# A change to a kernel

A Trainium2 kernel in raw Bass. Each change is traced through the code before it is run; then its result is given, and at the end why.

## The inputs

From the reference program:

~~~python
D_MODEL = 1024
BATCH = 1
SEQ = 256
DEPTH = 1
GRID_W = 64
MEM_LEN = 256
MEM_HEADS = 4
MEM_HEAD_DIM = 128
HEAD_DIM = 64
NA_HEADS = 8
NA_WIN_ROWS = 8
NA_WIN_COLS = 16
DIL_GROUPS = ((128, 1), (512, 4), (2048, 16))
DIL_HEADS_PER_GROUP = 4
DIL_HEADS = DIL_HEADS_PER_GROUP * len(DIL_GROUPS)
DIL_BLOCK = 128
T5_BUCKETS = 32
T5_MAX_DIST = 1024
N_EXPERTS = 32
TOP_K = 4
D_FF = D_MODEL
SWIGLU_ALPHA = 1.702
SWIGLU_LIMIT = 7.0
MOE_BLOCK = 128
RMS_EPS = 1e-6
NEG_INF = -1e30
N_BRANCH = 3
WIDTH_A = NA_HEADS * HEAD_DIM
WIDTH_B = DIL_HEADS * HEAD_DIM
WIDTH_B_OUT = DIL_HEADS_PER_GROUP * HEAD_DIM
WIDTH_C = MEM_HEADS * MEM_HEAD_DIM
IN_COLS = 3 * WIDTH_A + 3 * WIDTH_B + WIDTH_C + N_BRANCH * D_MODEL
kernel_name = "hybrid_gated_na_dilated_mem_moe_encoder"
_drawn_inputs = setup_inputs
def setup_inputs(seed: int = 0) -> dict:
    key = jax.random.key(seed)
    ks = jax.random.split(key, 24)
    f32 = jnp.float32
    nrm = lambda k, shape, s: jax.random.normal(k, shape, f32) * s
    L = DEPTH
    return {
        "x": nrm(ks[0], (BATCH, SEQ, D_MODEL), 1.0),
        "mem": nrm(ks[1], (BATCH, MEM_LEN, D_MODEL), 1.0),
        "attn_norm_g": 1.0 + nrm(ks[2], (L, D_MODEL), 0.02),
        "mem_norm_g": 1.0 + nrm(ks[3], (L, D_MODEL), 0.02),
        "w_in": nrm(ks[4], (L, D_MODEL, IN_COLS), D_MODEL ** -0.5),
        "w_mem_kv": nrm(ks[5], (L, D_MODEL, 2 * WIDTH_C), D_MODEL ** -0.5),
        "na_rpb": nrm(ks[6], (L, NA_HEADS, 2 * NA_WIN_ROWS - 1, 2 * NA_WIN_COLS - 1), 0.2),
        "t5_rel_bias": nrm(ks[7], (T5_BUCKETS, DIL_HEADS), 0.2),
        "w_branch_a": nrm(ks[8], (L, WIDTH_A, D_MODEL), WIDTH_A ** -0.5),
        "w_branch_b": nrm(ks[9], (L, WIDTH_B_OUT, D_MODEL), WIDTH_B_OUT ** -0.5),
        "w_branch_c": nrm(ks[10], (L, WIDTH_C, D_MODEL), WIDTH_C ** -0.5),
        "w_out": nrm(ks[11], (L, D_MODEL, D_MODEL), D_MODEL ** -0.5),
        "ffn_norm_g": 1.0 + nrm(ks[12], (L, D_MODEL), 0.02),
        "router_w": nrm(ks[13], (L, D_MODEL, N_EXPERTS), D_MODEL ** -0.5),
        "router_b": nrm(ks[14], (L, N_EXPERTS), 0.01),
        "expert_w_gate_up": nrm(ks[15], (L, N_EXPERTS, D_MODEL, 2 * D_FF), D_MODEL ** -0.5),
        "expert_b_gate_up": nrm(ks[16], (L, N_EXPERTS, 2 * D_FF), 0.02),
        "expert_w_down": nrm(ks[17], (L, N_EXPERTS, D_FF, D_MODEL), D_FF ** -0.5),
        "expert_b_down": nrm(ks[18], (L, N_EXPERTS, D_MODEL), 0.02),
        "final_norm_g": 1.0 + nrm(ks[19], (D_MODEL,), 0.02),
    }
def setup_inputs(seed=0):
    import zlib
    import numpy as np
    out = dict(_drawn_inputs(seed))
    spreads = {}
    factors = {'mem_norm_g': 5.021,
     'expert_b_gate_up': 5.124,
     'expert_b_down': 5.932,
     'final_norm_g': 8.055,
     'na_rpb': 2.867,
     't5_rel_bias': 6.426,
     'router_b': 3.416}
    for name, (base, spread) in spreads.items():
        noise = np.random.default_rng([zlib.crc32(name.encode()), seed]).standard_normal(out[name].shape)
        drawn = base * np.exp(spread * noise) if base else spread * noise
        out[name] = __import__('jax').numpy.asarray(drawn.astype(out[name].dtype))
    for name, factor in factors.items():
        out[name] = (out[name] * factor).astype(out[name].dtype)
    return out
~~~

## The kernel

This version passes the check below. Parts that the changes do not touch are left out, as marked.

~~~python
import math
from contextlib import ExitStack
import numpy as np
import concourse.bass as bass
from concourse import mybir
F32 = mybir.dt.float32
F32R = mybir.dt.float32r
I32 = mybir.dt.int32
ALU = mybir.AluOpType
ACT = mybir.ActivationFunctionType
AX_X = mybir.AxisListType.X
P = 128
D = 1024
KC = D // P
S = 256
T = S // P
MEM = 256
GRID_W, WIN_COLS, WIN_ROWS = 64, 16, 8
NA_HEADS, HD = 8, 64
DIL = (1, 4, 16)
DIL_WINDOW = (128, 512, 2048)
GROUP_HEADS = 4
DIL_HEADS = GROUP_HEADS * len(DIL)
MEM_HEADS, MEM_HD = 4, 128
T5_BUCKETS, T5_MAX_DIST = 32, 1024
EXPERTS, TOP_K = 32, 4
ALPHA, LIMIT, EPS = 1.702, 7.0, 1e-6
NEG = -1e30
# ... lines 29 to 31 left out
BLK = 64
CHUNK = 2048
RING = 20
FRONT_RING = 6
# ... lines 36 to 42 stand in the diff
REL = 2 * S
IMG = 3 * P
SLOTS_W = 256
FRONT = ([("mem", i) for i in range(4)] + [("in", i) for i in (15, 16)] + [("in", i) for i in range(15)]
# ... lines 47 to 50 left out
NF = len(FRONT)
OUT0 = NF - 4
# ... lines 53 to 56 left out
assert all(FRONT[i + 1] == (FRONT[i][0], FRONT[i][1] + 1) for i in WIDE_FIRST)
PLAIN = [sum(not kind.startswith("branch") for kind, _ in FRONT[:i]) for i in range(NF + 1)]
# ... lines 59 to 61 left out
OUTPUT_OF = [0, 1, 2, 3, 4, 5, 6, 6, 6, 7, 7, 7]
LAST_OF_B = (8, 11)
TURN_LAG, PV_LAG = 3, 4
STEP_AFTER = {6: 0, 7: 1, 10: 2, 11: 3, 12: 4, 13: 5, 18: 6, 19: 7, 20: 8, 22: 9, 23: 10, 24: 11, 27: 12, 28: 13, 29: 14,
# ... lines 66 to 74 stand in the diff
Q_SCALE = {0: HD ** -0.5, 1: HD ** -0.5, 6: HD ** -0.5, 7: HD ** -0.5, 8: HD ** -0.5,
           15: MEM_HD ** -0.5, 16: MEM_HD ** -0.5}
GATE_BRANCH = {**{i: (1, i - 17) for i in range(17, 21)}, **{i: (0, i - 25) for i in range(25, 29)},
# ... lines 78 to 95 left out
WEIGHT_PAIRS = ([(0, j) for j in range(0, KC, 2)]
# ... lines 97 to 101 left out
def build(nc, t):
# ... lines 103 to 111 left out
    with ExitStack() as ctx:
# ... lines 113 to 117 left out
        earlier = sb("earlier", [P, P])
        ones = sb("ones", [P, P])
        na_mask = sb("na_mask", [P, GRID_W])
# ... lines 121 to 124 left out
        xn = sb("x_normed", [P, T, D])
        hHL = sb("h_T_parts", [P, 2, KC, S], F32R)
        h_at = nc.sbuf_base - 2 * KC * S * 4
        rw = sb("router_w_sb", [P, KC, EXPERTS])
        rb = sb("router_b_sb", [P, EXPERTS])
        stack4 = sb("stack4", [P, EXPERTS])
        pick_raw = sb("pick_raw", [P, 2, EXPERTS + 1])
# ... lines 132 to 140 left out
        FRONT0, MOE0 = FRONT_SLOT * CHUNK, RING * CHUNK
        arena = nc.alloc_sbuf_tensor_at("arena", [P, FRONT0 + FRONT_WORK], F32, offset=base)
        ring = arena[:, 0:RING * CHUNK].rearrange("p (r c) -> p r c", r=RING)
        def split_at(name, at, *dims):
            return nc.alloc_sbuf_tensor_at(name, [P, *dims], F32R, offset=base + 4 * at)
        def area(off, *dims):
            n = int(np.prod(dims))
            assert off + n <= FRONT0 + FRONT_WORK
            flat = arena[:, off:off + n]
            if len(dims) == 2:
                return flat.rearrange("p (a b) -> p a b", a=dims[0])
            if len(dims) == 3:
                return flat.rearrange("p (a b c) -> p a b c", a=dims[0], b=dims[1])
            if len(dims) == 4:
                return flat.rearrange("p (a b c d) -> p a b c d", a=dims[0], b=dims[1], c=dims[2])
            return flat
        pT = area(FRONT0, 2, 2, 2, S)
        image = area(FRONT0 + 2048, IMAGES, 2, IMG)
        v = area(FRONT0 + 4352, T, 1280)
# ... lines 160 to 178 stand in the diff
        place = [MOE0]
        def moe(*dims):
            at = place[0]
            place[0] += int(np.prod(dims))
# ... lines 183 to 196 stand in the diff
        logits, top8, replaced = moe(T, 40), moe(T, 8), moe(T, 40)
        mask, neg_top = moe(T, EXPERTS), moe(T)
        prob, prob_m, w_sum, w_inv, w_sel = moe(T, EXPERTS), moe(T, EXPERTS), moe(T), moe(T), moe(T, EXPERTS)
        keys = moe(T, EXPERTS + 4)
        okeys = moe(T, EXPERTS)
        count, extra, ends = moe(EXPERTS), moe(EXPERTS), moe(EXPERTS)
# ... lines 203 to 209 stand in the diff
        first_in, t5_in_done, consts_in = sem("first_in"), sem("t5_in_done"), sem("consts_in")
        mem_in = [sem(f"mem_in{i}") for i in range(T)]
        x_in = sem("x_in")
        t5_saved = sem("t5_saved")
        image_in = [sem(f"image_in{i}") for i in range(IMAGES)]
        iota_in, b_dn_in, final_g_in = sem("iota_in"), sem("b_dn_in"), sem("final_g_in")
        branch_evac = sem("branch_evac")
        bias_in, bias_high, bias_ready, pick_ready = sem("bias_in"), sem("bias_high"), sem("bias_ready"), sem("pick_ready")
        out_saved = sem("out_saved")
        chunk_used = sem("chunk_used")
# ... lines 220 to 224 left out
        high_ready, low_ready = sem("high_ready"), sem("low_ready")
        normed = sem("normed")
        turned = sem("turned")
        h_high, h_low = sem("h_high"), sem("h_low")
# ... lines 229 to 236 left out
        merged_ready = sem("merged_ready")
        router_ps, top_ready = sem("router_ps"), sem("top_ready")
        mask_ready, rank_ps, wsel_ready = sem("mask_ready"), sem("rank_ps"), sem("wsel_ready")
        wT_ps, wT_ok = sem("wT_ps"), sem("wT_ok")
# ... lines 241 to 248 left out
        dve_chain = sem("dve_chain")
        eps_ready = sem("eps_ready")
        block = ctx.enter_context(nc.Block())
# ... lines 252 to 258 stand in the diff
            return front_fills(ring_slot(c)) + c // RING + 1
        ALL_CHUNKS = EXPERTS * EXPERT_CHUNKS
        def overflow_fills(j):
            first = j // 2 * 2
            main = sum(ring_slot(c) == ring_slot(first) for c in range(0, ALL_CHUNKS, 2))
            return front_fills(ring_slot(first)) + main + 1
        def bcast(ap, axis, n):
            dims = [list(d) for d in ap.ap]
            return bass.AP(ap.tensor, ap.offset, dims[:axis] + [[0, n]] + dims[axis:])
        def reversed_tiles(ap):
            dims = [list(d) for d in ap.ap]
            step, n = dims[-1]
            return bass.AP(ap.tensor, ap.offset + (P - 1) * step, dims[:-1] + [[P * step, n // P], [-step, P]])
        def output_parts(o):
            b, n = output_blocks(o)
            src = ps[:, 4 + o % 2, 0:n * S]
# ... lines 275 to 280 left out
        def _(sp):
            def load_weights(e, j, r):
                assert j % 2 == 0 and r % 2 == 0
                if j < KC:
                    src = w_gu[bass.ds(e, 1), :, j // 2, :].rearrange("o p c -> (o p) c")
                else:
                    src = w_dn[bass.ds(e, 1), :, (j - KC) // 2, :].rearrange("o p c -> (o p) c")
                sp.dma_start(ring[:, r:r + 2, :].rearrange("p r c -> p (r c)"), src).then_inc(landed[r], 16)
            for tt in range(T):
                sp.dma_start(mem_raw[:, tt, :], t["mem"].rearrange("b (t p) d -> (b p) t d", p=P)[:, tt, :]).then_inc(mem_in[tt], 16)
            sp.dma_start(ident[:], t["ident"]).then_inc(first_in, 16)
            sp.dma_start(g_rows[:], t["g_rows"]).then_inc(first_in, 16)
            for i in range(NF):
                if i == 1:
                    sp.dma_start(x[:], t["x"].rearrange("b (t p) d -> (b p) t d", p=P)).then_inc(x_in, 16)
                    sp.dma_start(t5_in[0:T5_BUCKETS, :], t["t5_rel_bias"]).then_inc(t5_in_done, 16)
                    sp.dma_start(t5_in[T5_BUCKETS:T5_BUCKETS + 3, :], t["group_of_head"]).then_inc(t5_in_done, 16)
                    sp.dma_start(onehot[:], t["bucket_onehot"]).then_inc(t5_in_done, 16)
                if i >= FRONT_RING:
                    sp.wait_ge(chunk_used, i - FRONT_RING + 1)
                kind, n = FRONT[i]
                dst = ring[:, i % FRONT_RING, :]
                if i in WIDE_FIRST or i in WIDE_LAST:
                    late = int(i in WIDE_LAST)
                    first = (n - late) * SLOTS_W
                    src = {"mem": w_mem, "in": w_in}[kind][:, 4 * late:4 * late + 4, first:first + 2 * SLOTS_W]
                    dst = dst.rearrange("p (k c) -> p k c", k=4)
                elif kind in ("mem", "in", "out"):
                    src = {"mem": w_mem, "in": w_in, "out": w_out}[kind][:, :, n * SLOTS_W:(n + 1) * SLOTS_W]
                    dst = dst.rearrange("p (k c) -> p k c", k=KC)
                elif kind == "branch_b":
                    src, dst = w_br[kind], dst.rearrange("p (k c) -> p k c", k=2)
                else:
# ... lines 314 to 325 stand in the diff
                    sp.wait_ge(t5_saved, 16)
                for u in range(2, NU):
                    if i != IMAGE_AFTER[u]:
                        continue
                    if u - 2 >= IMAGES:
                        sp.wait_ge(scores_drained, u - IMAGES + 1)
                    row = image_rows(u)
                    rows, row = (na_rows, row) if row < NA_HEADS else (t5_scratch, row - NA_HEADS)
                    sp.dma_start(image[:, (u - 2) % IMAGES], bass.AP(rows.tensor, row * REL, [[1, P], [REL, 2], [1, IMG]])
                                 ).then_inc(image_in[(u - 2) % IMAGES], 16)
            def load_bias():
                for part in range(2):
                    for h in range(2):
                        row = EXPERTS * (2 * part + h)
                        sp.dma_start(bias_raw[row:row + EXPERTS], b_gu[0].rearrange("e (b h c) -> h e b c", b=2, h=2)[h]
# ... lines 341 to 359 stand in the diff
            with sp.If(0 < n_over):
                sp.dma_start(far_iota, bass.AP(t["iota"].tensor, 0, [[0, P], [1, D]])).then_inc(iota_in, 16)
                with sp.Fori(0, MAX_OVERFLOW) as b:
                    with sp.If(b < n_over):
                        e_b = sp.value_load(ovf[0:1, bass.ds(b, 1)], min_val=0, max_val=EXPERTS - 1)
                        for j in range(0, EXPERT_CHUNKS, 2):
                            sp.wait_ge(chunk_used, b * EXPERT_CHUNKS + (NF + ALL_CHUNKS))
                            load_weights(e_b, j, ring_slot(j))
            for tt in range(T):
                sp.wait_ge(final_ready, 2 * tt + 2)
                sp.dma_start(t["out"].rearrange("b (t p) d -> (b p) t d", p=P)[:, tt, :], final[:, tt, :]).then_inc(out_saved, 16)
# ... lines 371 to 390 stand in the diff
                last = nc.gpsimd.tensor_scalar(xn[:, tt, :], x[:, tt, :], rstd[:, 2, tt:tt + 1], None, ALU.mult)
            last.then_inc(normed, 1)
        @block.tensor
        def _(pe):
            def mm(out, lhsT, rhs, start, stop, **kw):
                return nc.tensor.matmul(out, lhsT, rhs, start=start, stop=stop, **kw)
            def turn(src, m, first_bank):
                pe.wait_ge(normed, m + 1)
                for k in range(KC):
                    for tt in range(T):
                        last = nc.tensor.transpose(ps[:, first_bank + k // 2, (k % 2) * S + tt * P:(k % 2) * S + (tt + 1) * P],
                                                   src[:, tt, k * P:(k + 1) * P], ident[:])
# ... lines 403 to 461 left out
            def turn_x1(s):
                pe.wait_ge(front_evac, PLAIN[OUT0 + s + 1])
# ... lines 464 to 468 left out
            def router_part(s):
                pe.wait_ge(x1T_dve if s % 2 else x1T_act, s // 2 + 1)
                for k in range(2):
                    last = mm(ps[32 * s:32 * s + EXPERTS, 6, 0:S], rw[:, 2 * s + k, :], x1T[:, 2 * s + k, :], k == 0, k == 1)
                return last
            def parts_of_chunk(i, a, k, kc):
                if a == 0 and k % (kc // 2) == 0:
                    pe.wait_ge(high_ready, 2 * i + 1 + k // (kc // 2))
                if a == 2 and k == 0:
                    pe.wait_ge(low_ready, i + 1)
            def turn_merged(q):
                pe.wait_ge(merged_ready, q + 1)
                for k in range(2):
                    for tt in range(T):
                        last = nc.tensor.transpose(ps[:, MERGE_BANK[q], k * S + tt * P:k * S + (tt + 1) * P],
# ... lines 484 to 490 stand in the diff
                            if b == 0:
                                parts_of_chunk(i, a, k, KC)
                                if turn_no is not None and a < 2 and k % 2 == 0:
# ... lines 494 to 496 left out
                            else:
                                lhsT, rhs = h[:, ha, k, b * P:(b + 1) * P], w[:, wa, k, :]
                            last = mm(ps[:, PLAIN[i] % 2, b * S:(b + 1) * S], lhsT, rhs, a == 0 and k == 0, a == 2 and k == KC - 1)
# ... lines 500 to 506 stand in the diff
                    order += [(a, k, b) for a in range(3) for k in (2 * q, 2 * q + 1) for b in range(T)]
                for step, (a, k, b) in enumerate(order):
                    ha, wa = PART_PAIRS[a]
# ... lines 510 to 513 left out
                        if a < 2 and k % 2 == 0:
                            pe.wait_ge(h_low if a else h_high, 8 + k // 2 + 1)
                    last = mm(ps[:, PLAIN[i] % 2, b * S:(b + 1) * S], mergedHL[:, ha, k, b * P:(b + 1) * P], w[:, wa, k, :],
                              step == 0, (a, k) == (2, KC - 1), skip_group_check=True)
# ... lines 518 to 524 stand in the diff
                        pe.wait_ge(front_evac, PLAIN[i])
                    for a, (ha, wa) in enumerate(PART_PAIRS):
                        for k in range(4):
                            if tt == 0:
                                parts_of_chunk(i, a, k, 4)
                            last = mm(ps[:, (bank + tt) % 2, :], h[:, ha, 4 * late + k, tt * P:(tt + 1) * P], w[:, wa, k, :],
# ... lines 531 to 533 left out
                last.then_inc(chunk_used, 1)
            for i, (kind, n) in enumerate(FRONT):
                if i == 0:
                    pe.wait_ge(h_low, 1)
                if i == 1:
                    pe.wait_ge(gcols_ok, 1)
                    turn(xn, 1, 4)
                if i == 4:
                    pe.wait_ge(h_low, 8)
                    pe.wait_ge(t5_in_done, 48)
                    mm(ps[0:DIL_HEADS, 7, :], t5_in[:], onehot[:], True, True).then_inc(t5_ps, 1)
                if kind.startswith("branch"):
                    pe.wait_ge(scores_drained, NU)
                    if i - PLAIN[i]:
                        pe.wait_ge(branch_evac, i - PLAIN[i])
                    pe.wait_ge(out_low, {"branch_a": 6, "branch_c": 2, "branch_b": 8}[kind])
                    outs = {"branch_a": (2, 3, 4, 5), "branch_c": (0, 1), "branch_b": (6, 7)}[kind]
                    high = [b + a for b, n_blocks in map(output_blocks, outs) for a in range(n_blocks)]
# ... lines 552 to 558 stand in the diff
                                for k in range(kc):
                                    if half == 0 and tt == 0:
                                        parts_of_chunk(i, a, k, kc)
                                    lhsT = (lows[:, low[k]] if oa else qkP[:, high[k]])[:, tt * P:(tt + 1) * P]
                                    last = mm(ps[:, 2 + 2 * half + tt, :], lhsT, w[:, wa, k, half, :],
                                              k == 0 and a == 0, k == kc - 1 and a == 2)
                    last.then_inc(chunk_used, 1)
                elif i in WIDE_FIRST or i in WIDE_LAST:
# ... lines 567 to 591 left out
            pe.wait_ge(consts_in, 96)
# ... lines 593 to 600 left out
            def open_with_x(tt, hn):
                mm(ps[:, 4 + 2 * tt + hn, :], ident[:], x[:, tt, 512 * hn:512 * (hn + 1)], True, False, skip_group_check=True)
# ... lines 603 to 609 left out
            mm(ps[:, 7, 64:64 + EXPERTS], ones[:], mask[:, 1, :], False, True).then_inc(rank_ps, 1)
# ... lines 611 to 629 left out
            def gate_up(slot, k, xt, first=False):
                for b in range(2):
                    for h in range(2):
                        last = mm(ps[64 * h:64 * h + 64, b, :], xt[:, k, :],
                                  ring[:, slot, b * D + 512 * h:b * D + 512 * (h + 1)], first, k == KC - 1,
                                  skip_group_check=True)
                last.then_inc(chunk_used, 1)
# ... lines 637 to 644 left out
            def down(slot, j, bank):
                for kk in range(2):
                    k = 2 * (j - KC) + kk
                    for hn in range(2):
                        last = mm(ps[64 * hn:64 * hn + 64, bank, :], aT[:, k % 4, BLK * (k // 4):BLK * (k // 4) + BLK],
                                  ring[:, slot, kk * D + 512 * hn:kk * D + 512 * (hn + 1)],
                                  k == 0, k == KC - 1)
                last.then_inc(chunk_used, 1)
            pe.wait_ge(wsel_ready, 1)
# ... lines 654 to 667 stand in the diff
            gather_half(1, 2 * BLK, 2)
            def weights_landed(c):
                pe.wait_ge(landed[ring_slot(c)], 16 * fills_through(c))
            def down_products(n, bank, between=None):
                pe.wait_ge(aT_ready, n + 1)
                for j in range(KC, EXPERT_CHUNKS):
# ... lines 674 to 678 left out
                    down(ring_slot(c), j, bank)
            for n in range(EXPERTS):
                xt = XT[:, n // 2 % 2, :, BLK * (n % 2):BLK * (n % 2) + BLK]
# ... lines 682 to 685 left out
                if n == 0:
                    pe.wait_ge(wT_ok, 1)
                    pe.wait_ge(XT_ready, 1)
                elif n % 2 == 0:
                    pe.wait_ge(XT_ready, n + 2)
                for k in range(KC):
# ... lines 692 to 696 left out
                    gate_up(ring_slot(c), k, xt, n == 0 and k == 0)
                    if k == 3:
                        if n == 0:
# ... lines 700 to 712 stand in the diff
                    if k == 5 and n + 2 < EXPERTS:
                        pe.wait_ge(P_ready, n // 2 + 2)
                        if n >= 1:
                            pe.wait_ge(WT_ready, n)
                        gather_half(n % 2, 2 * BLK)
# ... lines 718 to 733 left out
            with pe.If(0 < n_over):
                with pe.Fori(0, MAX_OVERFLOW) as b:
                    with pe.If(b < n_over):
# ... lines 737 to 739 left out
                        for half in range(2):
                            pe.wait_ge(XT_ready, b * 2 + (EXPERTS + half))
# ... lines 742 to 746 left out
                        for k in range(KC):
                            if k % 2 == 0:
                                pe.wait_ge(landed[ring_slot(k)], (b + overflow_fills(k)) * 16)
# ... lines 750 to 758 left out
                        for j in range(KC, EXPERT_CHUNKS):
                            if j % 2 == 0:
                                pe.wait_ge(landed[ring_slot(j)], (b + overflow_fills(j)) * 16)
# ... lines 762 to 768 left out
        def _(act):
# ... lines 770 to 778 left out
            def high_of_turned(parts, turn_no, gain, banks, first=0):
                for q, bank in enumerate(banks, first):
                    act.wait_ge(turned, 4 * turn_no + q + 1)
                    if gain is None:
                        last = nc.scalar.copy(parts[:, 0, 2 * q:2 * q + 2, :], ps[:, bank, :].rearrange("p (k t) -> p k t", k=2))
                    else:
                        for k in (2 * q, 2 * q + 1):
                            last = nc.scalar.mul(parts[:, 0, k, :], ps[:, bank, (k % 2) * S:(k % 2 + 1) * S],
                                                 g_cols[:, gain * KC + k:gain * KC + k + 1])
                    last.then_inc(h_high, 1)
            def high_part(i):
                front_landed(act, i)
                if i >= 2:
# ... lines 792 to 798 stand in the diff
            act.wait_ge(gcols_ok, 1)
            high_of_turned(mHL, 0, 0, range(4))
            act.wait_ge(x_in, 16)
            square_sums(x, xn, 1)
            act.wait_ge(high_ready, 2)
# ... lines 804 to 814 left out
            def move_wide(i, tt):
                kind, n = FRONT[i - 1]
                src = ps[:, (PLAIN[i - 1] + tt) % 2, :]
                if kind == "mem":
                    e = nc.scalar.copy(mv[:, tt, :], src)
                elif n in V_COL:
                    e = nc.scalar.copy(v[:, tt, V_COL[n]:V_COL[n] + 512], src)
# ... lines 822 to 828 stand in the diff
                    high_of_turned(hHL, 1, 1, range(4, 8))
                if i in WIDE_LAST:
                    act.wait_ge(wide_done, WIDE_LAST.index(i) + 1)
                    move_wide(i, 0)
                merging = ONLY_B < i < OUT0
                if i + 2 < NF and not merging:
# ... lines 835 to 837 left out
                if i in WIDE_LAST:
                    act.wait_ge(chunk_used, i + 1)
                    move_wide(i, 1)
                elif kind in ("mem", "in") and i not in WIDE_FIRST:
                    act.wait_ge(chunk_used, i + 1)
                    if kind == "in" and n in GATE_BRANCH:
                        act.wait_ge(t5_saved, 16)
                        if n < 25 and i > LAST_A:
                            act.wait_ge(branch_evac, 2)
                    src = ps[:, PLAIN[i] % 2, :].rearrange("p (t c) -> p t c", t=2)
                    if kind == "mem":
                        if n < 2:
                            e = nc.scalar.copy(mkT[:, 2 * n:2 * n + 2, :], src)
                        else:
                            e = nc.scalar.copy(mv[:, :, (n - 2) * 256:(n - 1) * 256], src)
                    elif n in Q_SCALE and n < 15:
                        e = nc.scalar.mul(qkT[:, QKT[n]:QKT[n] + 2, :].rearrange("p b (t q) -> p b t q", t=T),
                                          reversed_tiles(src), Q_SCALE[n])
                    elif n in QKT:
                        e = nc.scalar.mul(qkT[:, QKT[n]:QKT[n] + 2, :], src, Q_SCALE.get(n, 1.0))
                    elif n in V_COL:
# ... lines 859 to 865 stand in the diff
                    high_of_turned(mergedHL, 2, None, MERGE_BANK[q:q + 1], q)
                    high_part(i + 2)
                    if i == OUT0 - 1:
                        high_of_turned(mergedHL, 2, None, MERGE_BANK[3:], 3)
                        nc.scalar.activation(sumsq[:, 3, 0:1], eps[:], ACT.Sqrt)
                if i in STEP_AFTER:
                    s = STEP_AFTER[i]
                    u = s - TURN_LAG
                    if 0 <= u < NU:
# ... lines 875 to 877 left out
                        nc.scalar.copy(pT[:, u % 2, 1], ps[:, 7, :].rearrange("p (k q) -> p k q", k=2)).then_inc(pT_act, 1)
# ... lines 879 to 883 left out
                    if 0 <= u < NU and u == last_unit_of(OUTPUT_OF[u]):
                        o = OUTPUT_OF[u]
                        act.wait_ge(pv_done, u + 1)
                        high, _, src = output_parts(o)
                        nc.scalar.copy(high, src).then_inc(out_high, 1)
            for c in range(4):
                act.wait_ge(front_evac, PLAIN[OUT0 + c + 1])
                if c:
                    act.wait_ge(square_parts, c)
                for tt in range(T):
                    last = nc.scalar.activation(sq_tmp[:, tt, :], x[:, tt, c * SLOTS_W:(c + 1) * SLOTS_W], ACT.Square,
                                                accum_out=part_sums[:, tt, c:c + 1])
                last.then_inc(square_parts, 1)
                if c % 2 == 0:
                    act.wait_ge(x1_turned, c + 1)
                    for k in (2 * c, 2 * c + 1):
                        last = nc.scalar.mul(x1T[:, k, :], ps[:, 2 + c, (k % 2) * S:(k % 2 + 1) * S],
                                             g_cols[:, 2 * KC + k:2 * KC + k + 1])
# ... lines 902 to 913 stand in the diff
                    c = 4 * half + k
                    last = nc.scalar.mul(xt[:, c, 0:width], ps[:, bank, k * P:k * P + width],
                                         g_cols[:, 3 * KC + c:3 * KC + c + 1])
                last.then_inc(XT_ready, 1)
            for half in range(2):
                move_gathered(half, XT[:, 0], 2 * BLK, half, 3 - half)
            def move_weights(n, wt_slot):
                act.wait_ge(WT_ps, n + 2)
                nc.scalar.copy(WT[:, wt_slot, :], ps[:, 3, 0:S]).then_inc(WT_ready, 1)
            def sigmoid(n):
                act.wait_ge(gate_ready, n + 1)
                nc.scalar.activation(sig, gate_c, ACT.Sigmoid, scale=ALPHA).then_inc(sig_ready, 1)
            def move_down(chunks, bank):
                act.wait_ge(chunk_used, chunks + NF)
                nc.scalar.copy(y_sb, ps[:, bank, :]).then_inc(y_ready, 1)
# ... lines 929 to 962 left out
        def _(dve):
# ... lines 964 to 969 left out
            def normalise(src, dst, m):
                dve.wait_ge(std_ready, m + 1)
                link(vec.reciprocal(rstd[:, m, :], rstd[:, m, :]))
                for tt in range(T):
                    last = vec.tensor_scalar(dst[:, tt, :], src[:, tt, :], rstd[:, m, tt:tt + 1], None, ALU.mult)
                last.then_inc(normed, 1)
            def low_of_turned(parts, turn_no, gain, banks, first=0):
                for q, bank in enumerate(banks, first):
                    dve.wait_ge(h_high, 4 * turn_no + q + 1)
                    high = parts[:, 0, 2 * q:2 * q + 2, :].bitcast(F32)
                    src = ps[:, bank, :].rearrange("p (k t) -> p k t", k=2)
                    if gain is None:
                        last = vec.tensor_tensor(parts[:, 1, 2 * q:2 * q + 2, :], src, high, ALU.subtract)
                    else:
                        for k in range(2):
                            c = gain * KC + 2 * q + k
                            last = vec.scalar_tensor_tensor(parts[:, 1, 2 * q + k, :], src[:, k, :], g_cols[:, c:c + 1],
# ... lines 987 to 993 stand in the diff
                return vec.tensor_tensor(m, m, g, ALU.add)
            vec.memset(eps[:], EPS).then_inc(eps_ready, 1)
            link(vec.memset(ones[:], 1.0))
            dve.wait_ge(gcols_ps, 1)
            vec.tensor_copy(g_cols[:], ps[:, 6, 0:4 * KC]).then_inc(gcols_ok, 1)
            normalise(mem_raw, mem_n, 0)
            front_landed(dve, 0)
            for h in range(2):
                half = slice(h * CHUNK // 2, (h + 1) * CHUNK // 2)
                vec.tensor_copy(wHL[:, 0, 0, half], ring[:, 0, half]).then_inc(high_ready, 1)
            dve.wait_ge(gcols_ok, 1)
            low_of_turned(mHL, 0, 0, range(4))
            normalise(x, xn, 1)
            low_of_turned(hHL, 1, 1, range(4, 8))
            dve.wait_ge(t5_ps, 1)
            vec.tensor_copy(t5_rows, ps[0:DIL_HEADS, 7, :]).then_inc(t5_copied, 1)
            for i, (kind, n) in enumerate(FRONT):
                if kind in ("branch_a", "branch_c"):
                    dve.wait_ge(chunk_used, i + 1)
                    dve.wait_ge(front_evac, PLAIN[i])
                    merge(ps[:, 2:4, :], int(kind != "branch_c"), 512 * n, 512, kind == "branch_c").then_inc(branch_evac, 1)
                if ONLY_B <= i < OUT0:
                    q = i - ONLY_B
                    dve.wait_ge(chunk_used, ONLY_B + 1)
# ... lines 1018 to 1025 left out
                if kind == "out":
                    dve.wait_ge(chunk_used, i + 1)
# ... lines 1028 to 1036 left out
                    if n == 3:
                        dve.wait_ge(square_parts, 4)
                        vec.tensor_reduce(sumsq[:, 2, :], part_sums, AX_X, ALU.add).then_inc(sums_ready, 1)
                if i in STEP_AFTER:
                    s = STEP_AFTER[i]
                    if s < NU:
# ... lines 1043 to 1046 left out
                        if kind_u != "C":
                            b = (s - 2) % IMAGES
                            dve.wait_ge(image_in[b], 16 * ((s - 2) // IMAGES + 1))
                            if kind_u == "A":
                                dve.wait_ge(consts_in, 96)
                                im = image[:, b].rearrange("p h (r c) -> p (h r) c", c=GRID_W)
                                link(vec.tensor_tensor(im, im, bcast(na_mask[:], 1, 2 * IMG // GRID_W), ALU.add))
                        for tt in range(T):
                            src = ps[:, 2:4, tt * S:(tt + 1) * S]
# ... lines 1056 to 1076 left out
                    if s < NU and s == last_unit_of(OUTPUT_OF[s]):
# ... lines 1078 to 1085 left out
                        for w in range(NU):
                            if OUTPUT_OF[w] == o:
                                p = scores[:, w % 4].rearrange("p h t k -> p (h t) k")
                                vec.tensor_tensor(p, p, bcast(inv_sum[:, o, :], 2, S), ALU.mult).then_inc(probs_ready, 1)
                    u = s - PV_LAG
                    if 0 <= u < NU and u == last_unit_of(OUTPUT_OF[u]):
                        dve.wait_ge(out_high, OUTPUT_OF[u] + 1)
                        high, low, src = output_parts(OUTPUT_OF[u])
                        vec.tensor_tensor(low, src, high.bitcast(F32), ALU.subtract).then_inc(out_low, 1)
# ... lines 1095 to 1100 left out
            vec.tensor_copy(router_parts, ps[:, 6, 0:S]).then_inc(parts_in, 1)
# ... lines 1102 to 1132 left out
            gather_matrix(BLK, BLK, iota[:, 0:BLK]).then_inc(P_ready, 1)
            link(vec.tensor_copy(count, ps[:, 7, 64:64 + EXPERTS]))
            dve.wait_ge(wT_ps, 1)
            vec.tensor_copy(wT_sel, ps[0:EXPERTS, 1, 0:S]).then_inc(wT_ok, 1)
            dve.wait_ge(bias_high, 1)
            lows = slice(2 * EXPERTS, 4 * EXPERTS)
            vec.tensor_copy(pick[:, 0, :].rearrange("p (h s) -> p h s", h=2), bcast(pick_raw[:, :, 0], 2, BLK)).then_inc(pick_ready, 1)
            vec.tensor_tensor(bias_parts[lows], bias_raw[lows], bias_parts[lows].bitcast(F32), ALU.subtract).then_inc(bias_ready, 1)
# ... lines 1141 to 1156 left out
            def pick_rows(pick_slot, e):
                vec.tensor_copy(pick[:, pick_slot, :].rearrange("p (h s) -> p h s", h=2),
                                bcast(pick_raw[:, :, e].rearrange("p h o -> p (h o)"), 2, BLK)).then_inc(pick_ready, 1)
            def expert(n, key_tile, slots, e, chunks, pick_next=None):
# ... lines 1161 to 1167 left out
                dve.wait_ge(chunk_used, chunks)
# ... lines 1169 to 1189 left out
            with dve.If(0 < n_over):
                dve.wait_ge(iota_in, 32)
                with dve.Fori(0, MAX_OVERFLOW) as b:
                    with dve.If(b < n_over):
# ... lines 1194 to 1197 left out
                        gather_matrix(0, BLK, slots).then_inc(P_ready, 1)
# ... lines 1199 to 1208 left out
def t5_bucket(rel):
    half = T5_BUCKETS // 2
# ... lines 1211 to 1215 left out
def constants():
# ... lines 1217 to 1228 left out
    na_mask = np.tile(np.where(ok, 0.0, NEG).astype(np.float32), (P // GRID_W, 1))[::-1].copy()
    pick = np.zeros((2, 2, EXPERTS, 2, EXPERTS + 1), np.float32)
    for h in range(2):
        pick[:, h, np.arange(EXPERTS), h, np.arange(EXPERTS)] = 1.0
    return {"pick": pick.reshape(P, 2, EXPERTS + 1), "bucket_onehot": onehot, "group_of_head": group, "na_mask": na_mask, "ident": np.eye(P, dtype=np.float32),
            "stack4": np.tile(np.eye(EXPERTS, dtype=np.float32), (4, 1)),
            "earlier": np.triu(np.ones((P, P), np.float32), 1), "iota": np.arange(D, dtype=np.float32)}
_DIRECT = ["x", "mem", "w_in", "w_mem_kv", "t5_rel_bias", "w_branch_a", "w_branch_b", "w_branch_c", "w_out", "router_w",
           "router_b", "expert_w_gate_up", "expert_b_gate_up", "expert_w_down", "expert_b_down", "final_norm_g"]
def kernel(**inputs):
    import concourse.bacc as bacc
# ... lines 1240 to 1245 left out
    rpb = np.asarray(inputs["na_rpb"])[0]
    rows = np.zeros((NA_HEADS, REL), rpb.dtype)
    dc = np.arange(-(WIN_COLS - 1), WIN_COLS)
# ... lines 1249 to 1255 stand in the diff
    build(nc, t)
    r = run_bass_kernel_spmd(nc, [{f"in_{n}": a for n, a in arrays.items()}], core_ids=[0])
    return np.asarray(r.results[0]["out_0"])
~~~

## The check

Each version is built for the chip and then run in the instruction-level simulator with its race detector on. The run must end, and the outputs must be finite and agree with the reference within bounds. A version can fail by a data race, a semaphore race, a deadlock, NaN or inf, wrong values, a read of memory that it has not written, or a refusal by the build. The simulator fills memory that was never written with NaN and refuses most reads of bytes that still belong to an earlier tile.

## Change 1, to the kernel above

~~~diff
--- before.py
+++ after.py
@@ -36,7 +36,8 @@
 SPLIT_SLOT = 6
 SCORE_SLOT = 10
 FRONT_SLOT = 12
-FRONT_WORK = 21248
+FRONT_WORK = 22784
+LATE_PARTS = (39, 41)
 IMAGES = 3
 EXPERT_CHUNKS = 12
 MAX_OVERFLOW = S * TOP_K // BLK
@@ -66,9 +67,10 @@
               30: 15}
 T5_STORE_AFTER = 11
 STEP_SLOT = {s: i for i, s in STEP_AFTER.items()}
+DOWN_BIAS_AT = {6: (0, 0), 7: (0, 1), 8: (1, 0), 9: (1, 1)}
 IMAGE_AFTER = {u: 9 if u < 2 + IMAGES else STEP_SLOT[u - IMAGES] + FRONT_RING for u in range(2, NU)}
-EARLY_AFTER = {36: 0, 37: 2, 40: 4, 41: 6}
-EARLY = 8
+EARLY_AFTER = {36: 0, 38: 2, 39: 4, 40: 6, 41: 8}
+FIRST_LAP = {10: 38, 18: 38, 12: 40, 16: 41, 14: NF}
 QK_DONE, QKV_DONE = {"C": 6, "A": 10, "B": 18}, {"C": 6, "A": 12, "B": 21}
 QKT = {0: 0, 1: 2, 2: 4, 3: 6, 6: 8, 7: 10, 8: 12, 9: 14, 10: 16, 11: 18, 15: 20, 16: 22}
 V_COL = {4: 0, 5: 256, 12: 512, 13: 768, 14: 1024}
@@ -160,19 +162,26 @@
         mv = area(FRONT0 + 6912, T, MEM_HEADS * MEM_HD)
         qkT = area(FRONT0 + 8192, 24, S)
         mkT = area(FRONT0 + 14336, MEM_HEADS, MEM)
-        gates = area(FRONT0 + 15360, 2, T, D)
+        gates = area(FRONT0 + 16384, T, D)
         onehot = area(FRONT0 + 4352, REL)[0:T5_BUCKETS + 3, :]
         t5_in = area(FRONT0 + 4864, DIL_HEADS)[0:T5_BUCKETS + 3, :]
         mem_raw = area(FRONT0, T, D)
-        mem_n = area(FRONT0 + 15360, T, D)
-        t5_rows = area(FRONT0 + 15360, REL)[0:DIL_HEADS, :]
+        mem_n = area(FRONT0 + 16384, T, D)
+        t5_rows = area(FRONT0 + 16384, REL)[0:DIL_HEADS, :]
         scores = ring[:, SCORE_SLOT:FRONT_SLOT, :].rearrange("p a (b h t k) -> p (a b) h t k", b=2, h=2, t=2)
         wHL = split_at("w_parts", SPLIT_SLOT * CHUNK, 2, 2, CHUNK)
         qkP = split_at("attention_parts", FRONT0 + 8192, 24, S)
         mkP = split_at("memory_parts", FRONT0 + 14336, MEM_HEADS, MEM)
-        mergedHL = split_at("merged_T_parts", SCORE_SLOT * CHUNK, 2, KC, S)
+        mergedHL = split_at("merged_T_parts", FRONT0 + 18432, 2, KC, S)
         mHL = split_at("mem_T_parts", FRONT0 + 8192, 2, KC, MEM)
-        x1T = nc.alloc_sbuf_tensor_at("x1_T", [P, KC, S], F32, offset=h_at)
+        late_parts = nc.alloc_sbuf_tensor_at("late_parts", [P, 2, CHUNK], F32R, offset=h_at)
+        def parts_at(i):
+            return late_parts[:] if i in LATE_PARTS else wHL[:, i % 2]
+        def gate_cols(buf, lo, width):
+            if buf:
+                return gates[:, :, lo:lo + width]
+            half = v[:, :, 0:512] if lo >= 512 else mv
+            return half[:, :, lo % 512:lo % 512 + width]
         XT = nc.alloc_sbuf_tensor_at("gathered_T", [P, 2, KC, 2 * BLK], F32, offset=h_at)
         bias_raw = nc.alloc_sbuf_tensor_at("bias_raw", [P, 2, 512], F32, offset=h_at + 4 * 2 * KC * 2 * BLK)
         bias_parts = nc.alloc_sbuf_tensor_at("bias_parts", [P, 2, 512], F32R, offset=h_at + 4 * (2 * KC * 2 * BLK + 2 * 512))
@@ -183,14 +192,14 @@
             return area(at, *dims)
         sq_tmp = area(MOE0, T, SLOTS_W)
         P_pair, PW = moe(T, 2 * BLK), moe(T, 2 * BLK)
-        wT_sel = area(place[0], S)[0:EXPERTS, :]
+        x1T = area(place[0], KC, S)
         WT = moe(2, S)
         ends_le = area(place[0], MAX_OVERFLOW, EXPERTS)
         gate_c, up_c = moe(512), moe(512)
         router_parts = area(place[0], S)
         sig = moe(512)
-        b_dn = area(place[0], D)[0:EXPERTS, :]
         y_sb, aT = moe(512), moe(4, P)
+        wT_sel = moe(S)[0:EXPERTS, :]
         pick = split_at("pick", place[0], 2, 2 * BLK)
         moe(2 * 2 * BLK)
         iota = moe(BLK)
@@ -203,7 +212,7 @@
         tmp_a, tmp_b = moe(T, EXPERTS), moe(T, EXPERTS)
         ovf_f = moe(MAX_OVERFLOW)
         part_sums = moe(T, 4)
-        final_g, far_iota = x[:, 0, :], x[:, 1, :]
+        final_g, far_iota, b_dn = x[:, 0, :], x[:, 1, :], x[0:EXPERTS, 1, :]
         final = xn[:]
         ps = ctx.enter_context(nc.psum_tensor("ps", [P, 8, 512], F32))
         landed = [sem(f"landed{i}") for i in range(RING)]
@@ -252,7 +261,7 @@
         def front_landed(eng, i):
             eng.wait_ge(landed[i % FRONT_RING], 16 * (i // FRONT_RING + 1))
         def ring_slot(c):
-            return (c + FRONT_SLOT) % RING
+            return (c + SCORE_SLOT) % RING
         def front_fills(r):
             return len(range(r, NF, FRONT_RING)) if r < FRONT_RING else 0
         def fills_through(c):
@@ -314,12 +323,21 @@
                     src, dst = w_br[kind][:, :, n * 512:(n + 1) * 512], dst.rearrange("p (k c) -> p k c", k=4)
                 sp.dma_start(dst, src).then_inc(landed[i % FRONT_RING], 16)
                 if i in EARLY_AFTER:
-                    if i == min(EARLY_AFTER):
+                    if i == 36:
                         sp.wait_ge(pv_done, NU)
-                    if i == OUT0 + 2:
+                    if i == 38:
+                        sp.wait_ge(branch_evac, 4)
+                    if i == 40:
                         sp.wait_ge(chunk_used, ONLY_B + 1)
                     c = EARLY_AFTER[i]
                     load_weights(*WEIGHT_PAIRS[c // 2], ring_slot(c))
+                if i == FRONT_RING - 1:
+                    sp.dma_start(na_mask[:], t["na_mask"]).then_inc(consts_in, 16)
+                    sp.dma_start(earlier[:], t["earlier"]).then_inc(consts_in, 16)
+                    sp.dma_start(stack4[:], t["stack4"]).then_inc(consts_in, 16)
+                    sp.dma_start(pick_raw[:], t["pick"]).then_inc(consts_in, 16)
+                    sp.dma_start(rw[:], t["router_w"].rearrange("l (k p) e -> (l p) k e", p=P)).then_inc(consts_in, 16)
+                    sp.dma_start(rb[:], bass.AP(t["router_b"].tensor, 0, [[0, P], [1, EXPERTS]])).then_inc(consts_in, 16)
                 if i == T5_STORE_AFTER:
                     sp.wait_ge(t5_copied, 1)
                     sp.dma_start(t5_scratch, t5_rows).then_inc(t5_saved, 16)
@@ -341,19 +359,16 @@
                                      ).then_inc(bias_in, 16)
             sp.wait_ge(merged_ready, 4)
             sp.dma_start(iota, bass.AP(t["iota"].tensor, 0, [[0, P], [1, BLK]])).then_inc(iota_in, 16)
-            sp.wait_ge(chunk_used, OUT0)
-            load_bias()
-            sp.dma_start(b_dn, t["expert_b_down"].rearrange("l e c -> (l e) c")).then_inc(b_dn_in, 16)
-            for c in range(EARLY, ALL_CHUNKS, 2):
-                r = ring_slot(c)
-                if c >= RING:
-                    sp.wait_ge(chunk_used, NF + c - RING + 2)
-                elif r < FRONT_RING:
-                    sp.wait_ge(chunk_used, max(i for i in range(NF) if i % FRONT_RING in (r, r + 1)) + 1)
-                else:
-                    sp.wait_ge(chunk_used, NF)
-                load_weights(*WEIGHT_PAIRS[c // 2], r)
-                if c == RING + 14:
+            for c, used in FIRST_LAP.items():
+                sp.wait_ge(chunk_used, used)
+                if used == NF:
+                    load_bias()
+                load_weights(*WEIGHT_PAIRS[c // 2], ring_slot(c))
+            for c in range(RING, ALL_CHUNKS, 2):
+                sp.wait_ge(chunk_used, NF + c - RING + 2)
+                load_weights(*WEIGHT_PAIRS[c // 2], ring_slot(c))
+                if c == RING + 4:
+                    sp.dma_start(b_dn, t["expert_b_down"].rearrange("l e c -> (l e) c")).then_inc(b_dn_in, 16)
                     sp.dma_start(final_g, bass.AP(t["final_norm_g"].tensor, 0, [[0, P], [1, D]])).then_inc(final_g_in, 16)
             sp.wait_ge(routed, 1)
             n_over = sp.value_load(ovf[0:1, MAX_OVERFLOW:MAX_OVERFLOW + 1], min_val=0, max_val=MAX_OVERFLOW)
@@ -371,20 +386,13 @@
             sp.wait_ge(out_saved, 32)
         @block.gpsimd
         def _(pool):
-            pool.wait_ge(mem_in[1], 16)
-            pool.dma_start(na_mask[:], t["na_mask"]).then_inc(consts_in, 16)
-            pool.dma_start(earlier[:], t["earlier"]).then_inc(consts_in, 16)
-            pool.dma_start(stack4[:], t["stack4"]).then_inc(consts_in, 16)
-            pool.dma_start(pick_raw[:], t["pick"]).then_inc(consts_in, 16)
-            pool.dma_start(rw[:], t["router_w"].rearrange("l (k p) e -> (l p) k e", p=P)).then_inc(consts_in, 16)
-            pool.dma_start(rb[:], bass.AP(t["router_b"].tensor, 0, [[0, P], [1, EXPERTS]])).then_inc(consts_in, 16)
             for i in range(NF):
                 front_landed(pool, i)
                 for h in range(2):
                     half = slice(h * CHUNK // 2, (h + 1) * CHUNK // 2)
                     pool.wait_ge(high_ready, 2 * i + h + 1)
-                    last = nc.gpsimd.tensor_tensor(wHL[:, i % 2, 1, half], ring[:, i % FRONT_RING, half],
-                                                   wHL[:, i % 2, 0, half].bitcast(F32), ALU.subtract)
+                    last = nc.gpsimd.tensor_tensor(parts_at(i)[:, 1, half], ring[:, i % FRONT_RING, half],
+                                                   parts_at(i)[:, 0, half].bitcast(F32), ALU.subtract)
                 last.then_inc(low_ready, 1)
             pool.wait_ge(rstd_ready, 1)
             for tt in range(T):
@@ -484,7 +492,7 @@
                                                    xn[:, tt, (2 * q + k) * P:(2 * q + k + 1) * P], ident[:])
                 last.then_inc(turned, 1)
             def products(i, h, weights_out, turn_no=None):
-                w = wHL[:, i % 2].rearrange("p a (k c) -> p a k c", k=KC)
+                w = parts_at(i).rearrange("p a (k c) -> p a k c", k=KC)
                 for b in range(2):
                     for a, (ha, wa) in enumerate(PART_PAIRS):
                         for k in range(KC):
@@ -500,7 +508,7 @@
                 last.then_inc(chunk_used, 1)
             def first_output():
                 i = OUT0
-                w = wHL[:, i % 2].rearrange("p a (k c) -> p a k c", k=KC)
+                w = parts_at(i).rearrange("p a (k c) -> p a k c", k=KC)
                 order = [(a, k, b) for b in range(T) for a in range(2) for k in range(4)]
                 order += [(2, k, b) for b in range(T) for k in range(4)]
                 for q in (2, 3):
@@ -518,7 +526,7 @@
                 last.then_inc(chunk_used, 1)
             def wide_products(i, h):
                 late = int(i in WIDE_LAST)
-                w = wHL[:, i % 2].rearrange("p a (k c) -> p a k c", k=4)
+                w = parts_at(i).rearrange("p a (k c) -> p a k c", k=4)
                 bank = PLAIN[i - late] % 2
                 for tt in range(T):
                     if not late and tt == 1 and i:
@@ -552,7 +560,7 @@
                     low = {"branch_a": [4 + b for b in high], "branch_b": [2 + b for b in high], "branch_c": [0, 1, 2, 3]}[kind]
                     lows = mkP if kind == "branch_c" else qkP
                     halves, kc = (2, 2) if kind == "branch_b" else (1, 4)
-                    w = wHL[:, i % 2].rearrange("p a (k h c) -> p a k h c", k=kc, h=halves)
+                    w = parts_at(i).rearrange("p a (k h c) -> p a k h c", k=kc, h=halves)
                     for half in range(halves):
                         for tt in range(T):
                             for a, (oa, wa) in enumerate(PART_PAIRS):
@@ -654,14 +662,10 @@
             for tt in range(T):
                 nc.tensor.transpose(ps[0:EXPERTS, 1, tt * P:(tt + 1) * P], w_sel[:, tt, :], ident[:]
                                     ).then_inc(wT_ps if tt else WT_ps, 1)
-            def open_sums():
-                pe.wait_ge(wT_ok, 1)
+            def add_down_bias(tt, hn):
                 pe.wait_ge(b_dn_in, 16)
-                open_with_x(1, 1)
-                for tt in range(T):
-                    for hn in range(2):
-                        mm(ps[:, 4 + 2 * tt + hn, :], wT_sel[:, tt * P:(tt + 1) * P], b_dn[:, 512 * hn:512 * (hn + 1)],
-                           False, False, skip_group_check=True)
+                mm(ps[:, 4 + 2 * tt + hn, :], wT_sel[:, tt * P:(tt + 1) * P], b_dn[:, 512 * hn:512 * (hn + 1)],
+                   False, False, skip_group_check=True)
             pe.wait_ge(P_ready, 1)
             pe.wait_ge(normed, 3)
             gather_half(0, 2 * BLK)
@@ -700,13 +704,15 @@
                             pe.wait_ge(bias_ready, 1)
                             pe.wait_ge(pick_ready, 1)
                             bias_rows(0, False)
+                            open_with_x(1, 1)
                         if n == 1:
-                            open_sums()
                             pe.wait_ge(act_ready, 1)
                             turn_act()
                         if n >= 2:
                             pe.wait_ge(y_ready, n - 1)
                             scatter((n - 2) % 2)
+                        if n in DOWN_BIAS_AT:
+                            add_down_bias(*DOWN_BIAS_AT[n])
                         if n >= 1:
                             pe.wait_ge(PW_ready, n)
                             turn_weights()
@@ -792,7 +798,7 @@
                     act.wait_ge(chunk_used, i - 1)
                 for h in range(2):
                     half = slice(h * CHUNK // 2, (h + 1) * CHUNK // 2)
-                    nc.scalar.copy(wHL[:, i % 2, 0, half], ring[:, i % FRONT_RING, half]).then_inc(high_ready, 1)
+                    nc.scalar.copy(parts_at(i)[:, 0, half], ring[:, i % FRONT_RING, half]).then_inc(high_ready, 1)
             act.wait_ge(eps_ready, 1)
             nc.scalar.activation(sumsq[:, 3, 0:1], eps[:], ACT.Sqrt)
             square_sums(mem_raw, mem_n, 0, arrive=mem_in)
@@ -822,7 +828,7 @@
                 else:
                     buf, c = GATE_BRANCH[n]
                     act.wait_ge(t5_saved, 16)
-                    e = nc.scalar.activation(gates[:, buf, tt, c * 256:c * 256 + 512], src, ACT.Sigmoid)
+                    e = nc.scalar.activation(gate_cols(buf, c * 256, 512)[:, tt, :], src, ACT.Sigmoid)
                 e.then_inc(front_evac, 1)
             for i, (kind, n) in enumerate(FRONT):
                 if i == 1:
@@ -859,7 +865,7 @@
                         e = nc.scalar.copy(v[:, :, V_COL[n]:V_COL[n] + 256], src)
                     else:
                         buf, c = GATE_BRANCH[n]
-                        e = nc.scalar.activation(gates[:, buf, :, c * 256:(c + 1) * 256], src, ACT.Sigmoid)
+                        e = nc.scalar.activation(gate_cols(buf, c * 256, 256), src, ACT.Sigmoid)
                     e.then_inc(front_evac, 1)
                 if merging:
                     q = i - ONLY_B - 1
@@ -902,12 +908,12 @@
                     last.then_inc(x1T_act, 1)
             act.wait_ge(sums_ready, 1)
             nc.scalar.activation(rstd[:, 2, :], sumsq[:, 2, :], ACT.Sqrt, scale=1.0 / D, bias=eps[:, 0:1]).then_inc(std_ready, 1)
-            act.wait_ge(bias_in, 64)
-            nc.scalar.copy(bias_parts[:], bias_raw[:]).then_inc(bias_high, 1)
             act.wait_ge(top_ready, 1)
             for tt in range(T):
                 last = nc.scalar.activation(prob[:, tt, :], logits[:, tt, 0:EXPERTS], ACT.Exp, bias=neg_top[:, tt:tt + 1])
             last.then_inc(probs_exp, 1)
+            act.wait_ge(bias_in, 64)
+            nc.scalar.copy(bias_parts[:], bias_raw[:]).then_inc(bias_high, 1)
             def move_gathered(half, xt, width, count_before, bank=3):
                 act.wait_ge(gathered, count_before + 1)
                 for k in range(4):
@@ -987,7 +993,7 @@
                                                             high[:, k, :], ALU.mult, ALU.subtract)
                     last.then_inc(h_low, 1)
             def merge(y, gate_buf, lo, width, add):
-                m, g = xn[:, :, lo:lo + width], gates[:, gate_buf, :, lo:lo + width]
+                m, g = xn[:, :, lo:lo + width], gate_cols(gate_buf, lo, width)
                 if not add:
                     return vec.tensor_tensor(m, g, y, ALU.mult)
                 link(vec.tensor_tensor(g, g, y, ALU.mult))
@@ -1249,7 +1255,7 @@
     for dr in range(-(S // GRID_W - 1), S // GRID_W):
         rows[:, GRID_W * dr + dc + S - 1] = rpb[:, dr + WIN_ROWS - 1, :]
     arrays["na_rows"] = rows
-    nc = bacc.Bacc("TRN2", target_bir_lowering=False, num_devices=1, dynamic_dma_scratch_size=8192)
+    nc = bacc.Bacc("TRN2", target_bir_lowering=False, num_devices=1, dynamic_dma_scratch_size=2048)
     t = {n: nc.dram_tensor(f"in_{n}", a.shape, mybir.dt.from_np(a.dtype), kind="ExternalInput").ap()
          for n, a in arrays.items()}
     t["out"] = nc.dram_tensor("out_0", (1, S, D), F32, kind="ExternalOutput").ap()
~~~

### Trace

**Step 1. The diff in order.**
- Constants: `FRONT_WORK` 21248 to 22784; `LATE_PARTS = (39, 41)`; `DOWN_BIAS_AT`; `EARLY_AFTER` loads c = 0, 2, 4, 6, 8; `FIRST_LAP` replaces the first lap of the weight loop.
- Layout: `gates` becomes one buffer at FRONT0+16384, with `mem_n` and `t5_rows` on it; the other gate buffer goes into `v` and `mv` through `gate_cols`; `mergedHL` moves from slots 10-11 to FRONT0+18432; `late_parts` takes the bytes of `hHL`; `x1T` moves into the MoE area.
- MoE area: `wT_sel` gets 256 floats of its own; `b_dn` moves to `x[0:EXPERTS, 1, :]`.
- `ring_slot` starts at slot 10.
- SP: a new wait in the early loads, constants loaded at i = 5, the first lap from a table, `b_dn` at c = 24.
- Pool: its DMAs are removed. Pool, PE and ACT use `parts_at(i)`.
- PE: `open_sums` is split into `open_with_x(1, 1)` at n = 0 and four bias matmuls at n = 6..9.
- ACT: the bias copy moves after the exponentials; gates go through `gate_cols`.
- DVE: `merge` uses `gate_cols`. Build: DMA scratch 8192 to 2048.

**Step 2. Chunk numbers and space.** FRONT holds 4 mem, 29 in, 5 branch and 4 out chunks, so NF = 42 and OUT0 = 38. Four merges run over `ONLY_B <= i < OUT0`, so ONLY_B = 34. This matches the literals 38 and 40. The arena grows by 1536 floats, or 6144 bytes, and the scratch constant falls by 6144. With Pool's printed DMAs gone, every DMA on the page is issued from SP, and the Trainium skill's DMA page says that HWDGE has no SBUF descriptor ring.

**Step 3. First-lap slots.** Slots are `(c + 10) % 20`: c=10 to 0-1, c=12 to 2-3, c=14 to 4-5, c=16 to 6-7, c=18 to 8-9. Slots 0-1 last hold front chunks 36 and 37, and the wait is 38. Slots 2-3 hold 38 and 39, wait 40. Slots 4-5 hold 40 and 41, wait 42. `wHL` fills slots 6-9; its odd half is last used by chunk 37, because 39 and 41 go to `late_parts`, so the 38 for c=18 suffices. Its even half ends with chunk 40, and c=16 waits for 41. All five hold.

**Step 4. Early loads.** c=0 takes slots 10-11, the scores, after `pv_done` NU. c=2 takes FRONT0 to +4096 (`pT`, most of `image`) and c=4 takes +4096 to +8192 (`v`, `mv`), both after `branch_evac` 4. Merges C and A have then read the gates held in `v` and `mv`. c=6 and c=8 cover the attention parts after chunk 34. Whether the gates are written into `v` and `mv` only after the last attention read rests partly on lines left out.

**Step 5. `late_parts` on `hHL`.** It has 4096 floats, like `hHL`. `high_part(39)` waits for `chunk_used` 38, past every in chunk. `XT` takes floats 0..2048, and `bias_raw` and `bias_parts` the rest. `load_bias` waits for NF = 42, so chunk 41 has finished with its parts.

**Step 6. MoE addresses, in floats from MOE0.** MOE0 = 20*2048 = 40960 and FRONT0 = 24576, so FRONT0+16384 is MOE0+0. `gates` covers 0..2048. `mergedHL` has 2*8*256 = 4096 floats and covers **2048..6144**: high part 2048..4096, low part 4096..6144.

The MoE allocations are `P_pair` and `PW` to 512, `WT` to 1024, `gate_c` and `up_c` to 2048, `sig` to 2560, `y_sb` to 3072, `aT` to 3584, `wT_sel` to 3840, `pick` to 4096, and `iota` 4096..4160. Then `logits`, `top8` and `replaced` reach 4336; `mask` and `neg_top` 4402; the probability group 4598; `keys` 4670; `okeys` 4734; `count`, `extra` and `ends` 4830; `tmp_a` and `tmp_b` 4958; `ovf_f` 4974; `part_sums` 4974..4982. The bound is 6400, so the assertion in `area` passes. The overlap with `mergedHL` needs lifetimes.

**Step 7. Is `x1T` written over live merged data?** `x1T` covers 512..2560. Only its k = 6, 7 (2048..2560) lie in `mergedHL`. Those belong to s = 3, and `turn_x1(3)` waits for `front_evac` of chunk 41, after the last output product. That overlap is ordered.

**Step 8. Is `iota` loaded over live merged data?** SP leaves its front loop after i = 41, whose wait is `chunk_used` >= 36, then runs `sp.wait_ge(merged_ready, 4)` and `sp.dma_start(iota, ...)`. Its destination, 4096..4160, is exactly `mergedHL[:, 1, 0, 0:64]`.

`merged_ready` 4 is reached before PE turns the last merged quarter and so before chunk 38 can finish. `first_output` reads `mergedHL[:, ha, k, ...]` for every k, and its second pair waits for `h_low`, the low part. The first `FIRST_LAP` wait, `chunk_used` 38, comes after the DMA is issued and guards only chunks up to 37. No semaphore orders this DMA after PE's read for chunk 38.

In the old layout `mergedHL` lay in slots 10-11, away from `iota`, so `merged_ready` was enough there. Here it is not: a DMA write and a TensorE read of the same bytes are unordered. In the simulator the DMA should land within about 2 µs of its issue, while four output chunks of 48 products each are still to run.

**Step 9. Same question for `part_sums`.** ACT waits for `front_evac` `PLAIN[OUT0 + c + 1]`, then writes `accum_out=part_sums[:, tt, c:c + 1]`. For c = 0 only chunk 38 has been evacuated. Floats 4974..4982 are `mergedHL[:, 1, 3, 110:118]`, and the output weights of chunks 39 to 41 still need that operand. The call for those chunks is in left-out lines, but `products` takes every k of its h, and the out projection has no other operand. This is a second unordered write.

**Step 10. Remaining places.** `b_dn` lands in `x[0:32, 1, :]` at c = 24, behind `chunk_used` NF+6, expert 0's sixth gate product. `open_with_x(1, 1)` is issued after the fourth, and the Trainium skill's TensorE page says matmuls complete in program order. Pool's read of x is behind `normed` 3, which PE awaits earlier. The bias matmuls wait for `b_dn_in`, and `wT_ok` stays at n = 0. `far_iota` overwrites `b_dn` only after the last weight waits, far past n = 9. ACT's bias copy still precedes `bias_ready`. These close.

**Step 11. Weighing.** Steps 8 and 9 are the same fault: `mergedHL` was placed on MoE buffers whose first writers wait only for the merge or for one output chunk. The `iota` load is met first and its missing order holds on every schedule. Wrong values would follow from `iota` numbers used as low parts, but the race detector should object at the access itself. The forecast is a data race between the `iota` DMA and TensorE's read of `mergedHL`.

Verdict before the run: it fails with a data race (chance of passing: 4 in 100).

### Result

The version failed with a data race.

~~~text
RaceCondition: Single-core race (core 0)
WRITE(arena_49) without proper synchronization with prior op READ(merged_T_parts_53) which is PE instruction #1659, but this WRITE is only synchronized with PE instructions through #1650. The current op is SDMA packets on HWDGE queue of SP (qSPDynamicHW) engines 0,1,2,3,4,5,6,7,8,9,10,11,12,13,14,15 (#72 on engine 0).
Prior Instruction I-2811 :  PE Matmult wait:S[h_low]>=9 out=[dt.float32@ps_set+512:[[4096, 128], [1, 256]]] in=[dt.float32r@w_parts_50_set:[[8192, 128], [1, 256]], dt.float32r@merged_T_parts_53_set+2048:[[4096, 128], [1, 128]]] start_tensor_calc=False stop_tensor_calc=False tile_size=(128, 128) tile_position=(0, 0) 
Current Instruction I-184 :  SP DMACopy wait:S[merged_ready]>=4 out=[dt.float32@arena_49_set+45056:[[47360, 128], [1, 64]]] in=[dt.float32@in_iota_set:[[0, 128], [1, 64]]] queue=qSPDynamicHW mode=Copy oob_is_err=True cce_op=AluOpType.bypass single_packet=False ant_dge_precooked=True  update:S[iota_in]+=16
~~~

## Trying a fix

Step 8 found it: arena offset 45056 is MOE0+4096, `iota`; `merged_T_parts` offset 2048 is the low part at the same float. `merged_ready` >= 4 covers PE only through #1650, not #1659. Both `iota` and Step 9's `part_sums` need bytes outside `mergedHL`.

~~~diff
--- before.py
+++ after.py
@@ -203,5 +203,5 @@
         pick = split_at("pick", place[0], 2, 2 * BLK)
         moe(2 * 2 * BLK)
-        iota = moe(BLK)
+        iota = area(MOE0 + 6144, BLK)
         logits, top8, replaced = moe(T, 40), moe(T, 8), moe(T, 40)
         mask, neg_top = moe(T, EXPERTS), moe(T)
@@ -212,5 +212,5 @@
         tmp_a, tmp_b = moe(T, EXPERTS), moe(T, EXPERTS)
         ovf_f = moe(MAX_OVERFLOW)
-        part_sums = moe(T, 4)
+        part_sums = area(MOE0 + 6144 + BLK, T, 4)
         final_g, far_iota, b_dn = x[:, 0, :], x[:, 1, :], x[0:EXPERTS, 1, :]
         final = xn[:]
~~~

`mergedHL` ends at MOE0+6144 and the arena at MOE0+6400. `iota` takes 6144..6208 and `part_sums` 6208..6216, where no printed front buffer lies, so the early writers leave the operand alone. Later MoE buffers shift down by 64 floats and end at 4910; their printed writers follow chunk 41. The remaining risk is a fault later in the run, in the `b_dn` load, the first lap or a left-out early writer. A pass is likely. Chance of passing: 77 in 100.

The patched version passed the check.

The pass confirms the placement in the simulator; the patched version was not run on a chip. The patch cures the fault: no wait is added, and the early `iota` load and the move of `mergedHL` both stay. It gives up 72 of the 256 floats between `mergedHL` and the arena's end. The two moves were not tested apart. Most writers of the shifted buffers are in left-out lines, so "follow chunk 41" covers few.

## Why change 1 failed

The deciding rule comes from the code and the message: a write into reused bytes must be ordered after the old reader's completion. Before the change `mergedHL` stood in slots 10-11, away from the MoE area, so waiting for the merges was enough.

A chip could be harmed (not run): the engines and DMA run in parallel, and numbers up to 63 could stand as low parts for remaining products of chunks 38 to 41.

The trace in hindsight. The forecast was right. Step 8 decided it, with the wait, the addresses and the victim that the message names.

One phrase there is too strong: "four output chunks of 48 products each are still to run". The message lists a chunk 38 product as prior to the write, and `order` puts that product (a = 1, k = 0, b = 0) fifth, so at most 187 of the 192 remained.

The failing run settles the `iota` pair only. Step 9's `part_sums` write recounts correctly, but no run reported it; the patched version moves it together with `iota`, so the pass does not show it to be a fault by itself. Step 9's call for chunks 39 to 41 is in left-out lines.

Step 4 says that the order of the gate writes into `v` and `mv` rests partly on left-out lines. It is wrong to say that merges C and A read the gates held there: `merge` is called with buffer `int(kind != "branch_c")`, so merge A reads `gates`, and of the two only merge C reads `v` and `mv`. The wait on `branch_evac` 4 covers it either way.

To carry over. When a buffer moves into an area that later code reuses, or an inserted allocation shifts the later ones, recompute the overlaps. For each first writer of shared bytes, check that its wait, or another order that it already has, implies that the old reader's last read has completed, not merely that an earlier stage has finished.
